# A change to a kernel

A Trainium2 kernel in raw Bass. Each change is traced through the code before it is run; then its result is given, and at the end why.

## The inputs

From the reference program:

~~~python
D_MODEL = 1024
BATCH = 1
SEQ = 512
DEPTH = 1
N_META = 16
EPS = 1e-6
NEG = -1e30
M_HEADS = 8
M_DQK = 64
M_DV = 128
M_CHUNK = 64
A_HEADS = 8
A_NOPE = 128
A_ROPE = 64
A_DV = 128
Q_LORA = 256
KV_LORA = 128
ROPE_THETA = 10000.0
Q_BLOCK = 128
N_EXPERTS = 32
TOP_K = 4
D_FF = 1024
SWIGLU_ALPHA = 1.702
SWIGLU_LIMIT = 7.0
MOE_BLOCK = 128
IN_SIZES = (M_HEADS * M_DQK, M_HEADS * M_DQK, M_HEADS * M_DV, M_HEADS * M_DV,
            2 * M_HEADS, 2 * M_HEADS, Q_LORA, KV_LORA, A_ROPE, 2 * D_MODEL)
D_IN = sum(IN_SIZES)
IN_OFFSETS = tuple(int(s) for s in np.cumsum(IN_SIZES)[:-1])
kernel_name = 'hybrid_mlstm_mla_moe_encoder'
_drawn_inputs = setup_inputs
def setup_inputs(seed: int = 0) -> dict:
    key = jax.random.key(seed)
    ks = jax.random.split(key, 22)
    f32 = jnp.float32
    def nrm(k, shape, scale):
        return jax.random.normal(k, shape, f32) * scale
    def gain(k, shape):
        return 1.0 + 0.02 * jax.random.normal(k, shape, f32)
    f_bias = jnp.linspace(3.0, 6.0, M_HEADS, dtype=f32)[None, None, :]
    return {
        'x': nrm(ks[0], (BATCH, SEQ, D_MODEL), 1.0),
        'meta_tokens': nrm(ks[1], (N_META, D_MODEL), 1.0),
        'norm_mix': gain(ks[2], (DEPTH, D_MODEL)),
        'w_in': nrm(ks[3], (DEPTH, D_MODEL, D_IN), D_MODEL ** -0.5),
        'm_b_i': nrm(ks[4], (DEPTH, 2, M_HEADS), 0.1),
        'm_b_f': f_bias + nrm(ks[5], (DEPTH, 2, M_HEADS), 0.1),
        'm_norm': gain(ks[6], (DEPTH, M_HEADS, M_DV)),
        'w_m_proj': nrm(ks[7], (DEPTH, M_HEADS * M_DV, D_MODEL), (M_HEADS * M_DV) ** -0.5),
        'a_w_uq': nrm(ks[8], (DEPTH, Q_LORA, A_HEADS, A_NOPE + A_ROPE), Q_LORA ** -0.5),
        'a_w_ukv': nrm(ks[9], (DEPTH, KV_LORA, A_HEADS, A_NOPE + A_DV), KV_LORA ** -0.5),
        'a_norm_q': gain(ks[10], (DEPTH, Q_LORA)),
        'a_norm_kv': gain(ks[11], (DEPTH, KV_LORA)),
        'w_a_proj': nrm(ks[12], (DEPTH, A_HEADS * A_DV, D_MODEL), (A_HEADS * A_DV) ** -0.5),
        'w_out': nrm(ks[13], (DEPTH, D_MODEL, D_MODEL), D_MODEL ** -0.5),
        'norm_ffn': gain(ks[14], (DEPTH, D_MODEL)),
        'w_router': nrm(ks[15], (DEPTH, D_MODEL, N_EXPERTS), D_MODEL ** -0.5),
        'b_router': nrm(ks[16], (DEPTH, N_EXPERTS), 0.01),
        'w1': nrm(ks[17], (DEPTH, N_EXPERTS, D_MODEL, 2 * D_FF), D_MODEL ** -0.5),
        'b1': nrm(ks[18], (DEPTH, N_EXPERTS, 2 * D_FF), 0.01),
        'w2': nrm(ks[19], (DEPTH, N_EXPERTS, D_FF, D_MODEL), D_FF ** -0.5),
        'b2': nrm(ks[20], (DEPTH, N_EXPERTS, D_MODEL), 0.01),
        'norm_final': gain(ks[21], (D_MODEL,)),
    }
def setup_inputs(seed=0):
    import zlib
    import numpy as np
    out = dict(_drawn_inputs(seed))
    spreads = {}
    factors = {'m_b_i': 22.425,
     'a_norm_q': 5.521,
     'a_norm_kv': 4.253,
     'b1': 21.918,
     'b2': 25.136,
     'norm_final': 7.527,
     'm_norm': 6.429,
     'norm_ffn': 2.782,
     'b_router': 3.472}
    for name, (base, spread) in spreads.items():
        noise = np.random.default_rng([zlib.crc32(name.encode()), seed]).standard_normal(out[name].shape)
        drawn = base * np.exp(spread * noise) if base else spread * noise
        out[name] = __import__('jax').numpy.asarray(drawn.astype(out[name].dtype))
    for name, factor in factors.items():
        out[name] = (out[name] * factor).astype(out[name].dtype)
    return out
~~~

## The kernel

This version passes the check below. Parts that the changes do not touch are left out, as marked.

~~~python
import numpy as np
from contextlib import ExitStack
import concourse.bass as bass
from concourse import mybir
F32 = mybir.dt.float32
BF16 = mybir.dt.bfloat16
I32 = mybir.dt.int32
ALU = mybir.AluOpType
ACT = mybir.ActivationFunctionType
AX = mybir.AxisListType
P = 128
D = 1024
KT = D // P
T = 512
META = 16
MT = T // P
TK = T + META
H = 8
PAIRS = H // 2
DQK, DV = 64, 128
NOPE, ROPE, ADV = 128, 64, 128
QL, KVL = 256, 128
E = 32
TOPK = 4
# ... lines 25 to 33 left out
CAP = 96
TT = CAP // 32
QR = D // 4
NQ = 18
# ... lines 38 to 45 left out
PLANES = TOPK
# ... lines 47 to 49 left out
K_ID, K_ONE, K_MF, K_MB, K_US, K_IO, K_EPS, K_HALF, K_QTR, K_SEL, K_KNO, K_KEY, K_RNK, K_ROW, K_KCOL, K_END = (
    0, 128, 256, 384, 512, 640, 672, 673, 674, 676, 708, 836, 868, 900, 932, 933)
def constant_tables():
# ... lines 53 to 74 left out
    pos = np.concatenate([np.arange(META, TK), np.arange(META)]).astype(np.float32)
# ... lines 76 to 79 left out
    row, other = 32 * (dim // 16) + H + dim % 16, (dim + half) % ROPE
# ... lines 81 to 87 left out
    pair = np.zeros((P, MT, TOPK, 2), np.float32)
# ... lines 89 to 109 left out
class Steps:
    def __init__(self, eng, sem, start=0, per=None):
        self.eng, self.sem, self.start, self.per, self.n = eng, sem, start, per, 0
    def did(self, ins):
        ins.then_inc(self.sem, 1)
        self.n += 1
    def settle(self):
        self.eng.wait_ge(self.sem, self.start + self.n)
    def alone(self, ins):
        self.did(ins)
        self.settle()
# ... lines 121 to 130 left out
def build(ctx, nc, x, meta, norm_mix, w_in, m_b_i, m_b_f, m_norm, w_m_proj, w_uq, w_ukv, a_norm_q,
# ... lines 132 to 135 left out
    def sem(name):
        return ctx.enter_context(nc.semaphore(name))
    def dram(name, shape, dt):
        return nc.dram_tensor(name, shape, dt, kind="Internal").ap()
    def view(t, at, *dims):
        n = 1
        for d in dims:
            n *= d
        v = t[:, at:at + n]
        if len(dims) == 2:
            v = v.rearrange("p (a b) -> p a b", a=dims[0])
        elif len(dims) == 3:
            v = v.rearrange("p (a b c) -> p a b c", a=dims[0], b=dims[1])
        return v
    ct = sb("ct", K_END)
    ident, ones = ct[:, K_ID:K_ID + P], ct[:, K_ONE:K_ONE + P]
    mask_f, mask_b = ct[:, K_MF:K_MF + P], ct[:, K_MB:K_MB + P]
    before = ct[:, K_US:K_US + P]
# ... lines 154 to 159 left out
    uT_sb = sb("uT_sb", KT * TK)
# ... lines 161 to 163 left out
    at_sb = sb("at_sb", H * T)
# ... lines 165 to 196 left out
    PS = ctx.enter_context(nc.psum_tensor("PS", [P, 8, BANK], F32))
# ... lines 198 to 205 left out
    junk2 = view(at_sb, 0, T)
    u_meta = view(at_sb, 3 * D, KT, 32)
# ... lines 208 to 226 left out
    wo_in, pe_h, h_out = map(sem, ("wo_in", "pe_h", "h_out"))
# ... lines 228 to 231 left out
    ints = sb("ints", 192 + TT * E + E, I32)
    ids_i = ints[:, 192 + TT * E:192 + TT * E + E]
    drow_i, over_i = ints[:, 0:16], ints[:, 16:16 + 2 * OVW + 1]
    drow_by = drow_i.rearrange("p (m k) -> p m k", m=MT)
    idx4, put4 = view(ints, 68, TT, E), view(ints, 192, TT, E)
    idx_g, idx_s = [ints[:, 164 + 3 * n:167 + 3 * n] for n in range(2)], [ints[:, 170 + 3 * n:173 + 3 * n] for n in range(2)]
    idx_ov = ints[:, 176:179]
    tabs = sb("tabs", 2 * TT * E + 2 * TT + 2 * MT * TOPK + 2 * TT * E)
    tab = view(tabs, 0, TT, E, 2)
    tab_ov = view(tabs, 2 * TT * E, TT, 2)
    AT_TOKEN = 2 * TT * E + 2 * TT + 2 * MT * TOPK
    token_of, plane_of = view(tabs, AT_TOKEN, TT, E), view(tabs, AT_TOKEN + TT * E, TT, E)
    pair = tabs[:, 2 * TT * E + 2 * TT:AT_TOKEN].rearrange("p (m k v) -> p m k v", m=MT, k=TOPK)
    b_r, top8, n_gt, thr, cnt, n_over, cum_over = col(E), col(MT, 8), col(MT), col(MT), col(E), col(E), col(E)
    perm_e = col(E)
    ov_e, ov_b, drow_f = col(OVW), col(OVW), col(MT, TOPK)
    gT = view(uT_sb, 2 * D, P)
    tab_e = view(uT_sb, 2 * D + 256, TT, 32, 2)
    key_row, above = view(uT_sb, 2 * D + 448, E), view(uT_sb, 2 * D + 480, E)
    short, ov_short = view(uT_sb, 2 * D + 512, E), view(uT_sb, 2 * D + 544, OVW)
    key_col, rank_col = view(uT_sb, 2 * D + 568, 1), view(uT_sb, 2 * D + 569, 1)
    above_all = view(uT_sb, 0, E, E)
    zeros = view(at_sb, 2 * D, D)
    waits_passed = sem("waits_passed")
    spare_zeroed = sem("spare_zeroed")
    gains_in, wr_in, b1f_in, b1_ready, b1_selected, xt_ready, xt_stored, pe_xt, xtT_ready, pe_lg = map(sem, (
        "gains_in", "wr_in", "b1f_in", "b1_ready", "b1_selected", "xt_ready", "xt_stored", "pe_xt", "xtT_ready", "pe_lg"))
    ex_in, ex_ready, sel_ready, pe_pos, pos_used, xtT0_ready, wrg_ready, rows_ready, table_ready, spare_in, placed, tab_in, idx4_ready = map(sem, (
        "ex_in", "ex_ready", "sel_ready", "pe_pos", "pos_used", "xtT0_ready", "wrg_ready", "rows_ready", "table_ready", "spare_in", "placed", "tab_in", "idx4_ready"))
    g_all_ready, pe_gT, gT_ready, pe_b2, sum_added = map(sem, ("g_all_ready", "pe_gT", "gT_ready", "pe_b2", "sum_added"))
    chunk_in = [sem(f"chunk_in{c}") for c in range(SLOTS)]
    xg_in, y_out = [[sem(f"{name}{n}") for n in range(2)] for name in ("xg_in", "y_out")]
    idx_ready, xgT_ready, w1_used, w2_used, pe_hid, hid_used = map(sem, (
        "idx_ready", "xgT_ready", "w1_used", "w2_used", "pe_hid", "hid_used"))
    g_ready, s_ready, act_ready, actT_ready, pe_y, y_ready = map(sem, (
        "g_ready", "s_ready", "act_ready", "actT_ready", "pe_y", "y_ready"))
# ... lines 268 to 281 stand in the diff
    def slot(n):
        return n * SLOT
    HALF = TK // 2
    w_misc = view(hm_sb, 0, KT, C_MISC)
    w_if = view(ring, slot(3), KT, P)
    perm = view(ring, slot(3) + KT * P, 2, P)
    un = view(ring, slot(4), 2, D)
    junk = view(ring, slot(5), SLOT)
    meta_sb = view(ring, slot(6), D)
    root = view(ring, slot(7), SLOT)
    zif, g_tmp, lf_hi = (view(mix_sb, (2 + n) * TK, TK) for n in range(3))
    li_row, lf_row, b_row = (view(at_sb, n * TK, TK) for n in range(3))
# ... lines 294 to 327 left out
    w_o = view(ring, slot(4), KT, D)
    xt_dram = dram("xt_dram", [T * 4, QR], F32)
    y_dram = dram("y_dram", [PLANES * T * 4, QR], F32)
    acc_dram = dram("acc_dram", [(T + SPARE) * 4, QR], F32)
# ... lines 332 to 334 left out
    y_by = y_dram.rearrange("(k m p c) n -> p k m (c n)", k=PLANES, m=MT, p=P)
    planes = [view(ring, slot(n), TOPK, D) for n in (8, 10, 4, 6)]
    w2_last = [view(ring, slot(n), 2, D) for n in range(4)]
    w2_last_pair = [view(ring, slot(2 * n), 2 * SLOT) for n in range(2)]
    y_over = view(at_sb, 0, TT, QR)
    tab_by = tab_dram.rearrange("(e q p) v -> e q p v", e=E, q=NQ)
# ... lines 341 to 347 left out
    gain_f, gain_l = view(at_sb, 0, D), view(at_sb, D, D)
    xt = view(hm_sb, 0, MT, D)
    xtT = [view(uT_sb, n * D, KT, P) for n in range(2)]
    sq_junk = view(uT_sb, KT * T - D, D)
    rt = [view(at_sb, 2 * D + n * MT * E, MT, E) for n in range(16)]
    (lg, gt, eq, eqn, sel, ex, rank, qn_r, drow, tmp_r) = rt[:10]
    selk, prod, prod_g = (view(at_sb, 2 * D + n * MT * E, TOPK, E) for n in range(10, 13))
# ... lines 355 to 364 stand in the diff
    xg = [view(mix_sb, n * TT * QR, TT, QR) for n in range(2)]
    xgT = [view(mix_sb, (2 + n) * TT * QR, KT, CAP) for n in range(2)]
    act_sb = view(mix_sb, 4 * TT * QR, TT, QR)
    actT = view(hm_sb, 0, KT, CAP)
    y_sb = [view(hm_sb, (1 + n) * TT * QR, TT, QR) for n in range(2)]
    s_sb, g_sb = view(hm_sb, 3 * TT * QR, TT, QR), view(hm_sb, 4 * TT * QR, TT, QR)
    hid_sb = view(low_sb, 0, TT, 2 * QR)
    l_sb = hid_sb[:, :, QR:2 * QR]
    b1_row = view(low_sb, TT * 2 * QR, 2 * QR)
# ... lines 374 to 381 left out
    w2_c = [view(ring, slot(CHUNK_SLOT[8 + c]), 2, D) for c in range(4)]
# ... lines 383 to 386 left out
    def group(pe, out, pairs):
        for n, (w, r) in enumerate(pairs):
            last = nc.tensor.matmul(out, w, r, start=n == 0, stop=n == len(pairs) - 1)
        return last
# ... lines 391 to 394 left out
    def passed(eng):
        eng.sem_inc(waits_passed, 1)
# ... lines 397 to 401 left out
    def _(sp):
# ... lines 403 to 406 left out
        sp.dma_start(ct[:, :], c_table).then_inc(const_in, 16)
# ... lines 408 to 454 left out
        for par in range(2):
            for n in range(2):
                sp.wait_ge(pe_g, 4 * PAIRS + 2 * par + n - 3)
                load_gates(par, n, (win, wap)[n], (C_G + D, 0)[n], par)
        sp.wait_ge(ao_ready, H + 1)
        sp.dma_start(w_o, wop).then_inc(wo_in, 16)
        with sp.Fori(1, KT // 2) as i:
            for par in range(2):
                for n in range(2):
                    sp.wait_ge(pe_g, i * 4 + (4 * PAIRS + 2 * par + n - 3))
                    passed(sp)
                    load_gates(par, n, (win, wap)[n], (C_G + D, 0)[n], i * 2 + par)
# ... lines 467 to 492 left out
        for c in range(4):
            load_w1(c, 0)
        def store_xt(m):
            sp.wait_ge(xt_ready, m + 1)
# ... lines 497 to 506 stand in the diff
        load_w2(1, 0)
        for k in range(KT):
            if k < KT - 1:
                sp.wait_ge(w1_used, k + 1)
# ... lines 511 to 513 left out
        sp.wait_ge(pos_used, IDS_KNOWN)
# ... lines 515 to 543 left out
        with sp.If(over > 0):
            sp.wait_ge(out_stored, 16 * MT)
            for m in range(MT):
                sp.dma_start(acc_rows[m * P:(m + 1) * P, :], xs[:, m, :]).then_inc(xt_stored, 16)
            sp.wait_ge(xt_stored, 32 * MT)
            with sp.Fori(0, over) as n:
# ... lines 550 to 552 left out
                for j in range(4):
                    sp.dma_start(tab_ov[32 * j:32 * j + 32], tab_by[bass.ds(expert, 1), bass.ds(first, TT), :, :].rearrange("e q p v -> p q (e v)")).then_inc(tabo_in, 16)
# ... lines 555 to 557 left out
            for m in range(MT):
                sp.dma_start(xs[:, m, :], acc_rows[m * P:(m + 1) * P, :]).then_inc(xt_stored, 16)
# ... lines 560 to 564 left out
    def _(pool):
        st = Steps(pool, pool_steps)
# ... lines 567 to 576 left out
        for n, m in enumerate(ORDER):
            r = P if m < MT else META
            pool.wait_ge(sumsq_x, n + 1)
            st.alone(nc.gpsimd.tensor_scalar(rstd[0:r, m:m + 1], ss[0:r, m:m + 1], 1.0 / D, EPS, ALU.mult, ALU.add))
# ... lines 581 to 587 left out
        st.settle()
        pool.sem_inc(pad_ready, 1)
        st.alone(nc.gpsimd.memset(zeros, 0.0))
        def clear_plane(k):
            pool.dma_start(y_by[:, bass.ds(k, 1), :, :].rearrange("p k m n -> p (k m) n"),
                           zeros.unsqueeze(1).broadcast_to([P, MT, D])).then_inc(spare_zeroed, 16)
# ... lines 594 to 618 left out
        st = Steps(pool, pool_steps, base_p)
        pool.dma_start(pair.rearrange("p m k v -> p (m k v)"), c_pair).then_inc(wr_in, 16)
# ... lines 621 to 626 left out
        pool.dma_start(tab_by.rearrange("e q p v -> e (q p v)"), c_spare).then_inc(spare_in, 16)
# ... lines 628 to 631 left out
        for n in range(3):
            st.alone(nc.gpsimd.tensor_copy(b1_low[:, :], b1_f[0:E, :]))
            nc.gpsimd.tensor_copy(b1_part[32 * n:32 * n + E, :], b1_low[:, :]).then_inc(b1_ready, 1)
            if n < 2:
                st.alone(nc.gpsimd.tensor_tensor(b1_f[0:E, :], b1_f[0:E, :], b1_low[:, :], ALU.subtract))
        pool.wait_ge(b1_ready, 3)
        for m in range(MT):
            pool.dma_start(b2_sb[E * m:E * m + E, :], b2).then_inc(wr_in, 16)
        def root_h(m):
            pool.wait_ge(sumsq_x, AT_H + m + 1)
            st.alone(nc.gpsimd.tensor_scalar(rstd[:, m:m + 1], ss[:, m:m + 1], 1.0 / D, EPS, ALU.mult, ALU.add))
            nc.gpsimd.tensor_tensor(rstd[:, m:m + 1], rstd[:, m:m + 1], half_col, ALU.pow).then_inc(rstd_ready, 1)
        def place(m):
            pool.wait_ge(rows_ready, m + 1)
            for k in range(TOPK):
                n = m * TOPK + k
                pool.indirect_dma_start(out=tab_dram, out_offset=bass.IndirectOffsetOnAxis(ap=drow_i[:, n:n + 1], axis=0),
                                        in_=pair[:, m, k, :], in_offset=None).then_inc(placed, 16)
        def gather(n, idx):
            for t in range(len(idx)):
                pool.indirect_dma_start(out=xg[n][:, t, :], out_offset=None, in_=xt_dram,
                                        in_offset=bass.IndirectOffsetOnAxis(ap=idx[t], axis=0),
                                        bounds_check=4 * T - 1, oob_is_err=False).then_inc(xg_in[n], 16)
# ... lines 655 to 657 left out
        for m in range(MT):
            if m == MT - 2:
                pool.wait_ge(pe_h, 2 * MT)
                for n in range(2):
# ... lines 662 to 675 stand in the diff
                                        in_=y_sb[n][:, t, :], in_offset=None,
                                        bounds_check=4 * PLANES * T - 1, oob_is_err=False).then_inc(y_out[n], 16)
        def add_rows(idx):
            for t in range(TT):
                pool.indirect_dma_start(out=acc_dram, out_offset=bass.IndirectOffsetOnAxis(ap=idx[:, t:t + 1], axis=0),
                                        in_=y_over[:, t, :], in_offset=None, compute_op=ALU.add).then_inc(y_out[0], 16)
        def gather_expert(i, r, at):
            n, g = r % 2, groups_at(i, r)
            e = i * PERIOD + r
            pool.wait_ge(xgT_ready, e - 1)
# ... lines 686 to 689 left out
            gather(n, [idx_g[n][:, t:t + 1] for t in range(g)])
# ... lines 691 to 701 left out
        for e in range(1, 4):
            if e >= 2:
                pool.wait_ge(xgT_ready, e - 1)
            gather(e % 2, [idx4[:, t, e:e + 1] for t in range(GROUPS[e])])
# ... lines 706 to 717 left out
        def root_end(m, n):
            pool.wait_ge(sumsq_x, AT_END + n * MT + m + 1)
            st.alone(nc.gpsimd.tensor_scalar(rstd[:, m:m + 1], ss[:, m:m + 1], 1.0 / D, EPS, ALU.mult, ALU.add))
# ... lines 721 to 724 left out
        with pool.If(over > 0):
            with pool.Fori(0, over) as n:
                pool.wait_ge(idx_ov_ready, n + 1)
                pool.wait_ge(y_out[0], n * 48 + PUTS)
                pool.wait_ge(xt_stored, 32 * MT)
                pool.wait_ge(y_out[1], PUTS)
                passed(pool)
                gather(0, [idx_ov[:, t:t + 1] for t in range(TT)])
# ... lines 733 to 738 left out
    def _(act):
        st = Steps(act, act_steps)
        with nc.allow_non_contiguous_dma(reason="a small vector turned to columns"):
            act.dma_start(g_mix, norm_mix.rearrange("(k p) -> p k", p=P)).then_inc(gain_in, 16)
        for n, m in enumerate(ORDER):
# ... lines 744 to 747 left out
            nc.scalar.activation(junk[0:r, 0:D], src, ACT.Square, accum_out=ss[0:r, m:m + 1]).then_inc(sumsq_x, 1)
# ... lines 749 to 753 left out
        nc.scalar.activation(g_tmp[64:128, :], g_tmp[64:128, :], ACT.Ln, bias=ct[64:128, K_ONE:K_ONE + 1]).then_inc(exp_out, 1)
# ... lines 755 to 771 left out
        def ml_pair(i, before):
# ... lines 773 to 791 left out
            for hh in range(2):
# ... lines 793 to 795 left out
                act.sem_inc(hss_ready, 1)
# ... lines 797 to 835 left out
        st = Steps(act, act_steps, base)
        def square(m):
            act.wait_ge(h_out, 2 * (m + 1))
# ... lines 839 to 848 left out
        def turned_gates(m):
            act.wait_ge(pe_gT, m + 1)
            nc.scalar.copy(gT[E * m:E * m + E, :], PS[E * m:E * m + E, 7, 0:P]).then_inc(gT_ready, 1)
# ... lines 852 to 854 left out
        square(1)
        for m in range(1, MT):
            if m < MT - 1:
                turned_gates(m - 1)
# ... lines 859 to 868 stand in the diff
            act.wait_ge(hid_used, e)
            nc.scalar.copy(b1_row, bank(B1_BANK)).then_inc(b1_copied, 1)
        def sigmoid(e, g):
            copied_b1(e)
            act.wait_ge(g_ready, e + 1)
            nc.scalar.activation(s_sb[:, 0:g], g_sb[:, 0:g], ACT.Sigmoid, scale=1.702).then_inc(s_ready, 1)
        def y_rows(e, g, dst, n, stored):
# ... lines 876 to 878 left out
            nc.scalar.copy(dst[:, 0:g], PS[:, Y_BANK:Y_BANK + g, 0:QR]).then_inc(y_ready, 1)
        def select(n, column):
            nc.scalar.copy(b1_sel[n][:, :], column.broadcast_to([P, 32])).then_inc(b1_selected, 1)
        act.sem_inc(y_ready, 1)
        act.wait_ge(pos_used, ORDER_KNOWN)
        for e in range(2):
            select(e, perm_e[:, e:e + 1])
        act.wait_ge(placed, 16 * MT * TOPK)
        act.dma_start(tab_e[0:E].rearrange("p q s v -> p (q s v)"), tab_by[:, 0:TT].rearrange("e q p v -> e (q p v)")).then_inc(tab_in, 16)
# ... lines 888 to 891 left out
        def expert_act(i, r, more=True):
            e = i * PERIOD + r
            sigmoid(e, groups_at(i, r))
            if more:
                select(r % 2, perm_e[:, bass.ds(e + 2, 1)])
# ... lines 897 to 915 left out
        with act.If(over > 0):
            with act.Fori(0, over) as n:
                act.wait_ge(pe_hid, n + E)
                select(0, ct[:, bass.ds(act.value_load(over_i[0:1, bass.ds(n, 1)], min_val=0, max_val=E - 1) + K_SEL, 1)])
                sigmoid(n + E, TT)
                y_rows(n + E, TT, y_over, 0, n * 48 + PUTS)
            act.wait_ge(xt_stored, 48 * MT)
# ... lines 923 to 926 left out
    def _(dve):
        st = Steps(dve, dve_steps)
# ... lines 929 to 973 left out
        for row, src, p0 in ((li_row, zif, 0), (lf_row, lf_hi, 64)):
# ... lines 975 to 989 left out
        dve.sem_inc(gates_ready, 1)
# ... lines 991 to 996 left out
        dve.sem_inc(gates_ready, 1)
# ... lines 998 to 1000 left out
        dve.sem_inc(low_used, 1)
# ... lines 1002 to 1008 left out
        dve.sem_inc(low_used, 1)
# ... lines 1010 to 1014 left out
        dve.sem_inc(low_used, 1)
        base = st.end()
        for s in (t_used, ao_ready, mix_ready):
            dve.sem_inc(s, 1)
        a_by = a_col.rearrange("p m (d g) -> p m d g", d=2)
        em_by = em_col.rearrange("p m (d g) -> p m d g", d=2)
        def ml_pair(i, before):
# ... lines 1022 to 1063 left out
            for hh in range(2):
# ... lines 1065 to 1077 left out
                dve.sem_inc(pv_used, 1)
# ... lines 1079 to 1091 left out
        with dve.Fori(0, PAIRS) as i:
# ... lines 1093 to 1114 left out
            def gate_mix(par):
                dve.wait_ge(pe_g, i * 4 + (2 * par + 2))
                st.settle()
# ... lines 1118 to 1143 left out
        with dve.Fori(0, KT // 2) as i:
            st = Steps(dve, dve_steps, i * (2 * DVE_MX) + base, 2 * DVE_MX)
            for par in range(2):
# ... lines 1147 to 1150 left out
                st.settle()
# ... lines 1152 to 1155 left out
        st = Steps(dve, dve_steps, base)
        V = nc.vector
        def add_h(m, c):
            dve.wait_ge(pe_h, 2 * m + c + 1)
            xo = xs[:, m, c * BANK:(c + 1) * BANK]
            V.tensor_tensor(xo, xo, bank(2 * (m % 2) + c), ALU.add).then_inc(h_out, 1)
# ... lines 1162 to 1164 left out
        def normed(m):
            dve.wait_ge(rstd_ready, AT_H + m + 1)
            dve.wait_ge(gains_in, 32)
            V.scalar_tensor_tensor(xt[:, m, :], xs[:, m, :], rstd[:, m:m + 1], gain_f, ALU.mult, ALU.mult).then_inc(xt_ready, 1)
        def choose(m):
# ... lines 1170 to 1175 left out
            st.did(V.tensor_scalar(gt[:, m, :], lg[:, m, :], top8[:, m, TOPK - 1:TOPK], None, ALU.is_gt))
            st.did(V.tensor_scalar(eq[:, m, :], lg[:, m, :], top8[:, m, TOPK - 1:TOPK], None, ALU.is_equal))
            st.settle()
            st.did(V.tensor_reduce(n_gt[:, one], gt[:, m, :], AX.X, ALU.add))
            st.did(V.tensor_tensor_scan(eqn[:, m, :], eq[:, m, :], tmp_r[:, m, :], 0.0, ALU.add, ALU.add))
            st.settle()
            st.alone(V.tensor_scalar(thr[:, one], n_gt[:, one], -1.0, TOPK + 0.5, ALU.mult, ALU.add))
            st.alone(V.scalar_tensor_tensor(eqn[:, m, :], eqn[:, m, :], thr[:, one], eq[:, m, :], ALU.is_lt, ALU.mult))
            V.tensor_tensor(sel[:, m, :], eqn[:, m, :], gt[:, m, :], ALU.add).then_inc(sel_ready, 1)
            dve.wait_ge(sel_ready, m + 1)
            st.alone(V.tensor_tensor_scan(ranked, sel[:, m, :], tmp_r[:, m, :], 0.0, ALU.add, ALU.add))
            st.did(V.tensor_tensor(ranked, ranked, sel[:, m, :], ALU.mult))
        def weigh(m):
            one, ranked = slice(m, m + 1), rank[:, m, :]
            dve.wait_ge(ex_ready, m + 1)
            st.alone(V.tensor_tensor(ex[:, m, :], ex[:, m, :], sel[:, m, :], ALU.mult))
            st.alone(V.tensor_reduce(n_gt[:, one], ex[:, m, :], AX.X, ALU.add))
            st.alone(V.reciprocal(n_gt[:, one], n_gt[:, one]))
            V.tensor_scalar(ex[:, m, :], ex[:, m, :], n_gt[:, one], None, ALU.mult).then_inc(g_all_ready, 1)
            st.alone(V.tensor_tensor(selk, ranked.unsqueeze(1).broadcast_to([P, TOPK, E]), choice_no, ALU.is_equal))
# ... lines 1196 to 1217 stand in the diff
            V.tensor_copy(drow_by[:, m, :], drow_f[:, m, :]).then_inc(rows_ready, 1)
        def add_b2(m, c):
            dve.wait_ge(pe_b2, MT * (1 - c) + m + 1)
            xo = xs[:, m, c * BANK:(c + 1) * BANK]
            V.tensor_tensor(xo, xo, bank(m), ALU.add).then_inc(sum_added, 1)
        st.did(V.memset(tmp_r, 0.0))
# ... lines 1224 to 1236 stand in the diff
                turned_h(m - 1)
            add_h(m, 0)
            if m >= 1:
                choose(m - 1)
                weigh(m - 1)
                normed(m - 1)
            add_h(m, 1)
            if m == MT - 1:
                turned_h(m)
            if m >= 1:
# ... lines 1247 to 1277 stand in the diff
            st.alone(V.tensor_scalar(plane, v, 1.0 / T, -(T - 1) / 2 / T, ALU.mult, ALU.add))
            st.alone(V.tensor_scalar(plane, plane, ROUND, -ROUND, ALU.add, ALU.add))
            st.alone(V.tensor_scalar(plane, plane, PLANES - 1.0, -float(T), ALU.min, ALU.mult))
            st.alone(V.tensor_tensor(of, v, plane, ALU.add))
        quarter = ct[:, K_QTR:K_QTR + 1]
        tokens(token_of, plane_of, tab[:, :, :, 0])
# ... lines 1284 to 1289 stand in the diff
        st.alone(V.tensor_scalar(short, short, FULL - 0.5, None, ALU.is_gt))
        st.alone(V.scalar_tensor_tensor(cnt, short, 32.0, cnt, ALU.mult, ALU.add))
        st.alone(V.tensor_scalar(n_over, cnt, 1.0 / CAP, -(1.0 + (CAP - 1) / 2) / CAP, ALU.mult, ALU.add))
        st.alone(V.tensor_scalar(n_over, n_over, ROUND, -ROUND, ALU.add, ALU.add))
# ... lines 1294 to 1299 left out
        st.settle()
# ... lines 1301 to 1303 left out
        st.alone(V.tensor_tensor(ov_cmp, ov_e.unsqueeze(2).broadcast_to([P, OVW, E]),
                                 expert_no.unsqueeze(1).broadcast_to([P, OVW, E]), ALU.is_equal))
# ... lines 1306 to 1310 left out
        st.settle()
        V.tensor_copy(over_i[:, 2 * OVW:2 * OVW + 1], cum_over[:, E - 1:E]).then_inc(table_ready, 1)
        def activate(e, g, rows, gates, following=None, before=None, at=0):
# ... lines 1314 to 1317 left out
            V.tensor_tensor(hid, PS[:, at:at + g, :], b1_row.unsqueeze(1).broadcast_to([P, g, 2 * QR]), ALU.add).then_inc(hid_used, 1)
            dve.wait_ge(hid_used, e + 1)
            V.tensor_scalar(gl, hid[:, :, 0:QR], 7.0, None, ALU.min).then_inc(g_ready, 1)
# ... lines 1321 to 1326 left out
            if following is not None:
                turned_x(*following)
# ... lines 1329 to 1343 left out
        for n in range(2):
            for t in range(GROUPS[E - 2 + n]):
                V.tensor_scalar(mine[n][:, t, :], token_no, token_of[:, t, E - 2 + n:E - 1 + n], None, ALU.is_equal).then_inc(mine_ready, 1)
        expert_dve(0, E - 1, False)
        adds = [2 * MT]
        def add_plane(m, k):
            V.tensor_tensor(xs[:, m, :], xs[:, m, :], planes[m][:, k, :], ALU.add).then_inc(sum_added, 1)
            adds[0] += 1
        def add_planes(ms):
            for m in ms:
                dve.wait_ge(x_tile_in[m], 32)
            for k in range(TOPK):
                for m in ms:
                    if k < BY_DVE[m]:
                        if k:
                            dve.wait_ge(sum_added, adds[0] + 1 - len(ms))
                        add_plane(m, k)
        def add_last(m):
            dve.wait_ge(pe_last, m + 1)
            dve.wait_ge(sum_added, adds[0])
            xo = xs[:, m, :].rearrange("p (j n) -> p j n", j=4)
            rows = PS[:, 4 * (m % 2):4 * (m % 2) + 4, 0:QR]
# ... lines 1366 to 1382 left out
        with dve.If(over > 0):
# ... lines 1384 to 1390 left out
            dve.wait_ge(xt_stored, 48 * MT)
# ... lines 1392 to 1394 left out
    def _(pe):
# ... lines 1396 to 1439 left out
        def sum_cq():
            pe.wait_ge(sq_ready, 3)
            group(pe, bank(3), [(ones, junk[:, TK + n * T:TK + (n + 1) * T]) for n in range(2)]).then_inc(pe_misc, 1)
        def turn_gates():
            pe.wait_ge(root_ready, 2)
            pe.wait_ge(gates_ready, 2)
            for m in range(MT):
                nc.tensor.transpose(PS[:, 3, m * 40:(m + 1) * 40], a_nat[0:40, META + m * P:META + (m + 1) * P], ident[0:40, 0:40])
                nc.tensor.transpose(PS[:, 3, 200 + m * 40:200 + (m + 1) * 40], em_nat[0:40, META + m * P:META + (m + 1) * P], ident[0:40, 0:40])
            nc.tensor.transpose(PS[:, 3, MT * 40:(MT + 1) * 40], a_rep[0:40, :], ident[0:40, 0:40]).then_inc(pe_misc, 1)
# ... lines 1450 to 1527 left out
        def att_start(i):
# ... lines 1529 to 1532 left out
            group(pe, bank(2), [(w_q[:, k, 2 * NOPE:2 * (NOPE + ROPE)], cqT[:, k, :]) for k in range(2)]).then_inc(pe_aq, 1)
# ... lines 1534 to 1545 left out
        def att_pair(i, filled=0):
# ... lines 1547 to 1564 left out
            def turn_p(m):
# ... lines 1566 to 1568 left out
                pair = pr[:, 2 * (m % 2):2 * (m % 2) + 2, :].rearrange("p a b -> p (a b)")
# ... lines 1570 to 1593 left out
            for hh in range(2):
# ... lines 1595 to 1598 left out
                group(pe, bank(4 + hh), vs).then_inc(pe_ao, 1)
# ... lines 1600 to 1607 left out
        with pe.Fori(0, KT // 2) as i:
            for par in range(2):
                for n in range(2):
# ... lines 1611 to 1616 left out
                    group(pe, bank(2 * par + n), [(w_f[par][n][:, k], src[:, k, :]) for k in range(KT)]).then_inc(pe_g, 1)
        pe.wait_ge(mix_ready, 2 * KT + 1)
        pe.wait_ge(wo_in, 16)
        def project(m, c, half):
            if half == 0 and m >= 2:
                pe.wait_ge(h_out, 2 * (m - 2) + c + 1)
# ... lines 1623 to 1626 left out
        def turn_h(m):
            pe.wait_ge(h_out, 2 * m + 2)
# ... lines 1629 to 1632 left out
        def logits(m):
            if m:
                pe.wait_ge(pos_used, m)
            pe.wait_ge(xtT0_ready, m + 1)
            pe.wait_ge(xtT_ready, m + 1)
            group(pe, PS[:, 6, 0:E], [(xtT[m % 2][:, k, :], w_r[:, k, :]) for k in range(KT)]).then_inc(pe_lg, 1)
        def positions(m):
            if m < MT - 1:
                pe.wait_ge(sel_ready, m + 1)
            for n in range(m):
                nc.tensor.matmul(PS[:, POS[m], E:2 * E], ones, sel[:, n, :], start=n == 0, stop=False)
            pe.wait_ge(sel_ready, m + 1)
            nc.tensor.matmul(PS[:, POS[m], E:2 * E], before, sel[:, m, :], start=m == 0, stop=True).then_inc(pe_pos, 1)
        def turn_gates(m):
            pe.wait_ge(g_all_ready, m + 1)
            if m:
                pe.wait_ge(gT_ready, m)
            nc.tensor.matmul(PS[E * m:E * m + E, 7, 0:P], ex[:, m, :], ident, start=True, stop=True).then_inc(pe_gT, 1)
        def bias2(c):
            for m in range(MT):
                nc.tensor.matmul(bank(m), gT[E * m:E * m + E, :], b2_sb[E * m:E * m + E, c * BANK:(c + 1) * BANK], start=True, stop=True).then_inc(pe_b2, 1)
        pe.wait_ge(wr_in, 128)
        pe.wait_ge(wrg_ready, 1)
        for m in range(MT):
            project(m, 0, 0)
            if m >= 2:
                turn_gates(m - 2)
# ... lines 1660 to 1662 left out
            if m >= 1:
                logits(m - 1)
            project(m, 1, 0)
            project(m, 1, 1)
# ... lines 1667 to 1688 stand in the diff
                pe.wait_ge(hid_used, e)
            pe.wait_ge(b1_copied, e)
            passed(pe)
            for j in range(4):
                last = nc.tensor.matmul(PS[32 * j:32 * j + 32, B1_BANK, :].rearrange("p (c n) -> p c n", c=2), b1_sel[n][:, :],
                                 b1_by[:, :, j * QR:(j + 1) * QR], start=True, stop=True)
            last.then_inc(pe_b1, 1)
        def up(e, n, k, g, at=0, pieces=4):
            if k % pieces == 0:
                pe.wait_ge(chunk_in[k], 16 if k % 2 else e * 16 + 16)
            for t in range(g):
                for j in range(4):
                    last = nc.tensor.matmul(PS[32 * j:32 * j + 32, at + t, :].rearrange("p (c n) -> p c n", c=2), xgT[n][:, k, 32 * t:32 * t + 32],
                                            w1_c[k][:, :, j * QR:(j + 1) * QR], start=k == 0, stop=k == KT - 1)
            last.then_inc(pe_hid if k == KT - 1 else w1_used, 1)
        def down(e, g, w2_in=w2_c, sems=(8, 10), landed=None):
            pe.wait_ge(actT_ready, e + 1)
            pe.wait_ge(y_ready, e + 1)
            for k in range(KT):
                if k % 4 == 0:
                    pe.wait_ge(chunk_in[sems[k // 4]], e * 16 + 16 if landed is None else landed)
                for t in range(g):
                    for j in range(4):
                        last = nc.tensor.matmul(PS[32 * j:32 * j + 32, Y_BANK + t, 0:QR], actT[:, k, 32 * t:32 * t + 32],
                                                w2_in[k // 2][:, k % 2, j * QR:(j + 1) * QR], start=k == 0, stop=k == KT - 1)
                if k % 2 == 1:
                    last.then_inc(pe_y if k == KT - 1 else w2_used, 1)
        def step(i, r, same_banks=True):
            e, n = i * PERIOD + r, r % 2
            pe.wait_ge(xgT_ready, e + 1)
            up_start(e, n, same_banks)
# ... lines 1720 to 1750 stand in the diff
        with nc.Fori(1, LAST_P, engines=[pe.engine], head_slot={pe.engine: 0}) as i:
            for r in range(PERIOD):
                step(i, r)
        step(0, E - 2)
        step(0, E - 1)
        def rows_of(m, n):
            for t in range(GROUPS[E - 2 + n]):
                for j in range(4):
                    r = slice(32 * j, 32 * j + 32)
                    last = nc.tensor.matmul(PS[:, 4 * (m % 2) + j, 0:QR], mine[n][r, t, m * P:(m + 1) * P], y_sb[n][r, t, :],
# ... lines 1761 to 1769 left out
        for m in range(MT):
# ... lines 1771 to 1776 left out
            for k in range(BY_DVE[m], TOPK):
                for j in range(4):
                    last = nc.tensor.matmul(PS[:, 4 * (m % 2) + j, 0:QR], ident, planes[m][:, k, j * QR:(j + 1) * QR],
                                            start=False, stop=k == TOPK - 1)
            last.then_inc(pe_last, 1)
        over = overflow(pe)
        with pe.If(over > 0):
            pe.wait_ge(last_added, MT)
            with pe.Fori(0, over) as n:
                pe.wait_ge(y_ready, n + (E + 1))
                pe.wait_ge(xgT_ready, n + (E + 1))
                up_start(n + E, 0)
# ... lines 1789 to 1793 left out
def kernel(**inputs):
# ... lines 1795 to 1803 left out
    out = nc.dram_tensor("out_dram", (T, D), F32, kind="ExternalOutput").ap()
    program(nc, *args, out)
    r = run_bass_kernel_spmd(nc, [{f"in_{n}": a for n, a in arrays.items()}], core_ids=[0])
    return r.results[0]["out_dram"].reshape(1, T, D)
~~~

## The check

Each version is built for the chip and then run in the instruction-level simulator with its race detector on. The run must end, and the outputs must be finite and agree with the reference within bounds. A version can fail by a data race, a semaphore race, a deadlock, NaN or inf, wrong values, a read of memory that it has not written, or a refusal by the build. The simulator fills memory that was never written with NaN and refuses most reads of bytes that still belong to an earlier tile. The race detector takes semaphore waits and drains, with what follows from them, as order. Queue order serves between TensorE's matmuls and transposes, except in the row-tile case below; on another engine it does not order a compute instruction's write after an earlier compute instruction's read, whatever the distance. It also counts as data races, when nothing orders them, two engines on one PSUM bank and 32-partition quadrant, reads included; two matmuls from different row tiles of one tiling mode into one bank and quadrant; and two Pool instructions in which different Q7 cores both read or both write the same 16 partitions, the cores being counted from each operand's start partition. A wait on an engine's compute instruction covers its earlier compute instructions. Most reads of SBUF or PSUM bytes last written under another tensor's name are refused, padding included.

## Change 1, to the kernel above

~~~diff
--- before.py
+++ after.py
@@ -268,14 +268,14 @@
     tabo_in, idx_ov_ready = sem("tabo_in"), sem("idx_ov_ready")
     pe_b1, b1_copied = sem("pe_b1"), sem("b1_copied")
     expert_steps = sem("expert_steps")
-    tab0_in, mine0_ready = sem("tab0_in"), sem("mine0_ready")
+    mine0_ready = sem("mine0_ready")
     BY_DVE = [3, 2, 2, 3]
     ROWS0_DONE, TOTALS_DONE, IDS_DONE, TABLE_DONE = MT + 1, MT + 2, MT + 3, MT + 4
     TOTALS_READ, ORDER_KNOWN, IDS_KNOWN = MT + 1, MT + 2, MT + 3
     PUTS, GATHERS = 16 * sum(GROUPS[0:E - 2:2]), 16 * sum(GROUPS[0::2])
     assert PUTS == 16 * sum(GROUPS[1:E - 2:2]) and GATHERS == 16 * sum(GROUPS[1::2])
     ROWS_ALL = sum(GROUPS)
-    POS = [6, 6, 6, 0]
+    POS = [6, 6, 6, 3]
     B1_BANK, Y_BANK = 7, 4
     token_in, mine_ready, pe_last, last_added = map(sem, ("token_in", "mine_ready", "pe_last", "last_added"))
     out_ready, out_stored = sem("out_ready"), sem("out_stored")
@@ -355,10 +355,9 @@
     ov_cmp, ov_tmp = view(uT_sb, 0, OVW, E), view(uT_sb, D, OVW, E)
     b2_sb = view(low_sb, 1024, D)
     FREE = 2 * D + 13 * MT * E
-    slot_no, mine0, tab0 = view(at_sb, FREE, TT, 32), view(at_sb, FREE + 96, 2, CAP), view(at_sb, FREE + 288, TT, 2)
-    less_spare, base0, row0, key0, rest0 = (view(at_sb, FREE + 294 + 4 * n, 3) for n in range(5))
-    token1 = view(at_sb, FREE + 316, 2, 2)
-    idx0 = ints[:, 179:182]
+    slot_no, mine0 = view(at_sb, FREE, TT, 32), view(uT_sb, 2 * D + 600, MT, CAP)
+    key0 = view(at_sb, FREE + 294, MT)
+    xg0_bank = PS[:, 0:TT, 0:QR]
     token_no = view(uT_sb, 0, T)
     mine = [view(uT_sb, T + n * TT * T, TT, T) for n in range(2)]
     end_junk = view(mix_sb, 0, D)
@@ -497,10 +496,6 @@
             sp.dma_start(xt_rows[m * P:(m + 1) * P, :], xt[:, m, :]).then_inc(xt_stored, 16)
         for m in range(MT - 1):
             store_xt(m)
-            if m == 1:
-                sp.wait_ge(placed, 16 * 2 * TOPK)
-                for j in range(4):
-                    sp.dma_start(tab0[32 * j:32 * j + 32], tab_by[0:1, 0:TT, :, :].rearrange("e q p v -> p q (e v)")).then_inc(tab0_in, 16)
         sp.wait_ge(pe_h, 2 * MT)
         load_w2(0, 0)
         store_xt(MT - 1)
@@ -662,14 +657,9 @@
                     st.did(nc.gpsimd.memset(xg[n], 0.0))
             if m >= 1 and m < MT - 1:
                 root_h(m + 1)
-            if m == 2:
-                pool.wait_ge(tab0_in, 64)
-            if m == MT - 1:
-                pool.wait_ge(xt_stored, 16 * MT)
-                pool.wait_ge(idx4_ready, 1)
-                gather(0, [idx0[:, t:t + 1] for t in range(TT)])
             place(m)
-        pool.wait_ge(idx4_ready, 2)
+        pool.wait_ge(xt_stored, 16 * MT)
+        pool.wait_ge(idx4_ready, 1)
         def put_rows(n, idx, g):
             for t in range(g):
                 pool.indirect_dma_start(out=y_dram, out_offset=bass.IndirectOffsetOnAxis(ap=idx[:, t:t + 1], axis=0),
@@ -859,10 +849,10 @@
                 turned_h(m)
             else:
                 turned_h(m)
-                turned_gates(m - 1)
             exp_gates(m)
             if m < MT - 1:
                 square(m + 1)
+        turned_gates(MT - 2)
         turned_gates(MT - 1)
         def copied_b1(e):
             act.wait_ge(pe_b1, e + 1)
@@ -1196,22 +1186,21 @@
             dve.wait_ge(g_all_ready, m + 1)
             st.alone(V.tensor_tensor(prod_g, selk, ex[:, m, :].unsqueeze(1).broadcast_to([P, TOPK, E]), ALU.mult))
             st.did(V.tensor_reduce(pair[:, m, :, 1], prod_g, AX.X, ALU.add))
-        def first_rows():
-            V_ = PS[:, 5, 0:2 * TT].rearrange("p (t v) -> p t v", t=TT)
+        def turned_x(n, gathers, g):
+            dve.wait_ge(xg_in[n], gathers - 16 * TT if n == 0 else gathers)
+            V.transpose(xgT[n].rearrange("p k (t c) -> p t k c", t=TT)[:, 0:g], xg[n].rearrange("p t (c k) -> p t k c", k=KT)[:, 0:g]).then_inc(xgT_ready, 1)
+        def turned_first():
             dve.wait_ge(pe_pos, ROWS0_DONE)
-            st.alone(V.tensor_tensor(row0, V_[:, :, 1], less_spare, ALU.mult))
-            st.alone(V.tensor_tensor(row0, row0, base0, ALU.add))
-            V.scalar_tensor_tensor(idx0, V_[:, :, 0], 4.0, row0, ALU.mult, ALU.add).then_inc(idx4_ready, 1)
+            V.transpose(xgT[0].rearrange("p k (t c) -> p t k c", t=TT), xg0_bank.rearrange("p t (c k) -> p t k c", k=KT)).then_inc(xgT_ready, 1)
         def slots_of(m):
             dve.wait_ge(pe_pos, m + 1)
             pos = PS[:, POS[m], E:2 * E]
-            if m >= 2:
-                st.alone(V.scalar_tensor_tensor(key0[:, 0:1], pos[:, 0:1], 1.0, sel[:, m, 0:1], ALU.add, ALU.mult))
-                V.tensor_scalar(mine0[:, m - 2, :], slot_no.rearrange("p t c -> p (t c)"), key0[:, 0:1], None, ALU.is_equal).then_inc(mine0_ready, 1)
+            st.alone(V.scalar_tensor_tensor(key0[:, m:m + 1], pos[:, 0:1], 1.0, sel[:, m, 0:1], ALU.add, ALU.mult))
+            V.tensor_scalar(mine0[:, m, :], slot_no.rearrange("p t c -> p (t c)"), key0[:, m:m + 1], None, ALU.is_equal).then_inc(mine0_ready, 1)
             V.scalar_tensor_tensor(drow[:, m, :], expert_no, float(32 * NQ), pos, ALU.mult, ALU.add).then_inc(pos_used, 1)
             dve.wait_ge(pos_used, m + 1)
             if m == MT - 1:
-                first_rows()
+                turned_first()
                 weigh(m)
             st.alone(V.tensor_tensor(prod, selk, drow[:, m, :].unsqueeze(1).broadcast_to([P, TOPK, E]), ALU.mult))
             st.alone(V.tensor_reduce(drow_f[:, m, :], prod, AX.X, ALU.add))
@@ -1224,13 +1213,6 @@
         dve.wait_ge(wr_in, 128)
         for t in range(TT):
             st.did(V.tensor_scalar(slot_no[:, t, :], expert_no, 32.0 * t + 1, None, ALU.add))
-        st.did(V.memset(token1, 1.0))
-        st.did(V.scalar_tensor_tensor(rest0[:, 0:1], ct[:, K_QTR:K_QTR + 1], -32.0, pair[:, 0, 0, 0:1], ALU.mult, ALU.add))
-        st.settle()
-        for n in range(2):
-            st.did(V.tensor_copy(token1[:, n, 0:1], pair[:, 2 + n, 0, 0:1]))
-        for t in range(TT):
-            st.did(V.tensor_scalar(less_spare[:, t:t + 1], rest0[:, 0:1], -4.0, -4.0 * (PLANES * T + 32 * t), ALU.mult, ALU.add))
         st.settle()
         for m in range(MT):
             if m >= 1:
@@ -1247,31 +1229,23 @@
                 slots_of(m - 1)
         last = MT - 1
         normed(last)
-        dve.wait_ge(tab0_in, 64)
-        st.did(V.tensor_scalar(base0, tab0[:, :, 0], 4.0, ct[:, K_QTR:K_QTR + 1], ALU.mult, ALU.add))
         choose(last)
         slots_of(last)
         dve.wait_ge(pe_pos, TOTALS_DONE)
-        st.did(V.tensor_copy(cnt, PS[:, 6, 2 * E:3 * E]))
-        st.did(V.scalar_tensor_tensor(key_row, PS[:, 6, 2 * E:3 * E], 32.0, ct[:, K_KEY:K_KEY + E], ALU.mult, ALU.add))
-        st.did(V.scalar_tensor_tensor(key_col, PS[:, 6, 3 * E:3 * E + 1], 32.0, ct[:, K_KCOL:K_KCOL + 1], ALU.mult, ALU.add))
+        st.did(V.tensor_copy(cnt, PS[:, 3, 2 * E:3 * E]))
+        st.did(V.scalar_tensor_tensor(key_row, PS[:, 3, 2 * E:3 * E], 32.0, ct[:, K_KEY:K_KEY + E], ALU.mult, ALU.add))
+        st.did(V.scalar_tensor_tensor(key_col, PS[:, 3, 3 * E:3 * E + 1], 32.0, ct[:, K_KCOL:K_KCOL + 1], ALU.mult, ALU.add))
         st.settle()
         dve.sem_inc(pos_used, 1)
         st.alone(V.tensor_scalar(above, key_row, key_col, None, ALU.is_gt))
         st.alone(V.tensor_reduce(rank_col, above, AX.X, ALU.add))
         dve.wait_ge(pos_used, TOTALS_READ)
         V.tensor_scalar(perm_e, ct[:, K_RNK:K_RNK + E], rank_col, None, ALU.is_equal).then_inc(pos_used, 1)
-        def turned_x(n, gathers, g):
-            dve.wait_ge(xg_in[n], gathers)
-            V.transpose(xgT[n].rearrange("p k (t c) -> p t k c", t=TT)[:, 0:g], xg[n].rearrange("p t (c k) -> p t k c", k=KT)[:, 0:g]).then_inc(xgT_ready, 1)
         dve.wait_ge(pe_pos, IDS_DONE)
         dve.wait_ge(pos_used, ORDER_KNOWN)
         V.tensor_copy(ids_i[0:E, :], PS[0:E, 0, 0:E]).then_inc(pos_used, 1)
-        turned_x(0, 48, TT)
         for m in range(MT):
             add_b2(m, 1)
-        for m in range(MT):
-            add_b2(m, 0)
         dve.wait_ge(pe_pos, TABLE_DONE)
         st.alone(V.tensor_copy(tab, PS[:, 3, 0:2 * TT * E].rearrange("p (t v e) -> p t e v", t=TT, v=2)))
         def tokens(of, plane, v, st=st):
@@ -1284,6 +1258,8 @@
         st.did(V.tensor_scalar(put4, tab[:, :, :, 0], 4.0, quarter, ALU.mult, ALU.add))
         st.settle()
         V.tensor_scalar(idx4, token_of, 4.0, quarter, ALU.mult, ALU.add).then_inc(idx4_ready, 1)
+        for m in range(MT):
+            add_b2(m, 0)
         turned_x(1, 48, TT)
         st.alone(V.tensor_tensor(above_all, key_row.unsqueeze(1).broadcast_to([P, E, E]), key_row.unsqueeze(2).broadcast_to([P, E, E]), ALU.is_gt))
         st.alone(V.tensor_reduce(short, above_all, AX.X, ALU.add))
@@ -1667,22 +1643,27 @@
             if m >= 1:
                 positions(m - 1)
         last = MT - 1
+        def rows_first(m):
+            pe.wait_ge(xt_ready, m + 1)
+            pe.wait_ge(mine0_ready, m + 1)
+            for t in range(TT):
+                for j in range(4):
+                    row = nc.tensor.matmul(xg0_bank[32 * j:32 * j + 32, t, :], mine0[:, m, 32 * t:32 * t + 32], xt[:, m, j * QR:(j + 1) * QR],
+                                           start=m == 0, stop=m == last)
+            return row
         turn_h(last)
+        logits(last)
+        rows_first(0)
+        rows_first(1)
+        positions(last)
+        rows_first(2)
+        rows_first(last).then_inc(pe_pos, 1)
         turn_gates(last - 1)
-        logits(last)
-        positions(last)
-        pe.wait_ge(mine0_ready, 2)
-        for t in range(TT):
-            for n in range(2):
-                for j in range(4):
-                    row = nc.tensor.matmul(PS[32 * j:32 * j + 32, 5, 2 * t:2 * t + 2], mine0[:, n, 32 * t:32 * t + 32], token1[:, n, :], start=n == 0, stop=n == 1)
-        row.then_inc(pe_pos, 1)
         pe.wait_ge(pos_used, MT)
-        group(pe, PS[:, 6, 2 * E:3 * E], [(ones, sel[:, n, :]) for n in range(MT)])
+        group(pe, PS[:, 3, 2 * E:3 * E], [(ones, sel[:, n, :]) for n in range(MT)])
         for j in range(4):
-            totals = group(pe, PS[E * j:E * j + E, 6, 3 * E:3 * E + 2], [(sel[:, n, :], ones[:, 0:2]) for n in range(MT)])
+            totals = group(pe, PS[E * j:E * j + E, 3, 3 * E:3 * E + 2], [(sel[:, n, :], ones[:, 0:2]) for n in range(MT)])
         totals.then_inc(pe_pos, 1)
-        turn_gates(last)
         def up_start(e, n, same_banks=True):
             pe.wait_ge(b1_selected, e + 1)
             if same_banks:
@@ -1720,31 +1701,33 @@
             for k in range(KT):
                 up(e, n, k, groups_at(i, r), pieces=PIECES.get(i * PERIOD + r, 4) if isinstance(i, int) else 4)
             down(e - 1, groups_at(i, r - 1))
-        pe.wait_ge(h_out, 2 * MT)
-        pe.wait_ge(pos_used, ORDER_KNOWN)
-        nc.tensor.matmul(PS[0:E, 0, 0:E], ct[0:E, K_ROW:K_ROW + E], perm_e[0:E, :], start=True, stop=True).then_inc(pe_pos, 1)
-        pe.wait_ge(gT_ready, MT)
-        pe.wait_ge(pos_used, IDS_KNOWN)
-        bias2(1)
         pe.wait_ge(xtT_ready, MT)
         pe.wait_ge(xtT0_ready, MT)
-        pe.wait_ge(idx4_ready, 1)
-        pe.wait_ge(b1_ready, 3)
-        up_start(0, 0, False)
         pe.wait_ge(xgT_ready, 1)
         for k in range(KT):
             up(0, 0, k, TT, Y_BANK, PIECES[0])
             if k == 1:
+                turn_gates(last)
+                pe.wait_ge(pos_used, ORDER_KNOWN)
+                nc.tensor.matmul(PS[0:E, 0, 0:E], ct[0:E, K_ROW:K_ROW + E], perm_e[0:E, :], start=True, stop=True).then_inc(pe_pos, 1)
+            if k == 2:
+                pe.wait_ge(gT_ready, MT)
+                pe.wait_ge(pos_used, IDS_KNOWN)
+                bias2(1)
+            if k == 3:
+                pe.wait_ge(b1_ready, 3)
+                up_start(0, 0, False)
                 pe.wait_ge(sum_added, MT)
-                bias2(0)
-            if k == 2:
-                pe.wait_ge(sum_added, 2 * MT)
                 pe.wait_ge(tab_in, 16)
                 for j in range(4):
                     for t in range(TT):
                         for v in range(2):
                             row = nc.tensor.matmul(PS[32 * j:32 * j + 32, 3, (2 * t + v) * E:(2 * t + v + 1) * E], tab_e[0:E, t, :, v], perm_e[0:E, :], start=True, stop=True)
                 row.then_inc(pe_pos, 1)
+            if k == 5:
+                pe.wait_ge(idx4_ready, 1)
+                bias2(0)
+        pe.wait_ge(sum_added, 2 * MT)
         step(0, 1, False)
         for r in range(2, PERIOD):
             step(0, r)
~~~

### Trace

1. Hunks in order.
   - Semaphore `tab0_in` goes, and `POS[3]` moves from bank 0 to bank 3.
   - `mine0` moves to `uT_sb` at 2D+600 with MT blocks. `key0` becomes MT columns at FREE+294. `xg0_bank` is banks 0 to 2, columns 0:256. `token1`, `idx0`, `base0`, `row0`, `rest0` and `less_spare` go.
   - SP loses its `placed` wait and the `tab0` loads.
   - Pool loses the gather for expert 0, and its `idx4_ready` wait drops from 2 to 1.
   - ACT runs `turned_gates(2)` after `exp_gates(3)`.
   - DVE replaces `first_rows` with `turned_first`, subtracts 48 in `turned_x` for n = 0, reads totals in bank 3, and moves `add_b2(m, 0)` after `idx4`.
   - PE adds `rows_first` and moves gates, ids, bias, b1 and table work between the `up` pieces.

2. Space. `mine0` is 4*96 = 384 words, at 2648 to 3032 of `uT_sb`. `key_col` and `rank_col` end at 2D+570 = 2618, and `sq_junk` starts at 4096-1024 = 3072. `xtT` ends at 2048. `uT_sb` holds 8*528 = 4224. FREE = 2048+1664 = 3712, so `slot_no` is 3712 to 3808 and `key0` 4006 to 4010, inside 4096. `mine[1]` (2048 to 3584) overlaps `mine0`, but DVE writes it at the end, after its own `dve.wait_ge(pe_pos, ROWS0_DONE)`, which covers the PE reads. The old uT readers on PE precede `pe_h`, for which DVE waits in `add_h`. The placements on left-out lines cannot be checked.

3. Is the arithmetic of the direct gather right? `key0` = (pos+1)*sel and `slot_no[t, c]` = 32t+c+1, so slot 0 matches 1 and slot 95 matches 96. An unselected token gives key 0 and matches nothing; pos 96 and above is left to overflow. The matmul into `xg0_bank[32j:32j+32, t]` takes `mine0[:, m, 32t:32t+32]` against quarter j of `xt`. The old gather put row 4*token+j on those partitions, which is the same layout. Empty slots become 0, as the memset plus bounds skip made them.

4. Accumulation. For each (t, j), m = 0 has `start=True`, which clears bank t in quadrant j only; m = 1, 2, 3 add. Between these calls `positions(last)` writes bank 3, while `logits(last)` came earlier in bank 6. Nothing clears bits in banks 0 to 2. K is 128 everywhere here, so only column tiles differ.

5. Are banks 0 to 3 free at that point? `add_h(2, ·)` reads banks 0 and 1, and `add_h(3, ·)` reads 2 and 3. `turn_h(last)` waits for `h_out` 8 before any of the new writes, so all eight reads are finished.

6. Waits of `rows_first`. Calls 0 and 1 need `mine0_ready` 1 and 2, which come from `slots_of(0)` and `slots_of(1)` in the DVE loop, whose `pe_pos` 1 and 2 were issued in the PE loop. Call 2 needs 3, from `slots_of(2)`. Call 3 needs `xt_ready` 4 (`normed(last)` precedes `choose(last)`) and `mine0_ready` 4, which DVE gives after `pe_pos` 4, and `positions(last)` is already issued. `rows_first(last)` then makes 5 = ROWS0_DONE. No cycle.

7. Bank 3: DVE reads `pos` for `key0` and `drow` before `pos_used` 4, and PE waits for `pos_used` MT before writing totals. Totals raise `pe_pos` to 6, and DVE reads `PS[:, 3, ...]` and settles before `pos_used` 5. `bias2(1)` reaches bank 3 only after IDS_KNOWN, 7. The whole-bank bit clear by the totals harms no open group.

8. `turned_first` reads PSUM on DVE. The four-dimensional view (t stride 512, k 1, c 8) has the same form as the one from `xg`, fp32 in and out. The Trainium skill lets VectorE read PSUM at any dtype, and a single instruction may read several banks. PE next writes bank 0 at k == 1, after `xgT_ready` 1. In between it writes only banks 7, 3, and 4 to 6.

9. `up(0, ...)` now starts early in banks 4 to 6. `xtT_ready` and `xtT0_ready` at MT close the `turned_h` reads. Could ACT still read logits in bank 6? The body of `exp_gates` is left out. The old totals wrote bank 6 after `pos_used` 4, also ahead of `weigh(last)` and its `ex_ready` wait, so a PSUM read there would already have been unordered. The logits read in `choose` precedes `xgT_ready` on DVE.

10. Gates. PE `turn_gates(2)` needs `gT_ready` 2, from the ACT loop at m = 2. ACT copies it after `exp_gates(3)`. `turn_gates(3)` at k == 1 needs `g_all_ready` 4, from `weigh(3)`, which runs after `turned_first` and needs `ex_ready` 4 from ACT, issued before ACT stops on `pe_gT` 3. That resolves. k == 2 waits for `gT_ready` 4.

11. k == 1 gives ids, `pe_pos` 7, then DVE gives `pos_used` 7. k == 2 runs `bias2(1)`, and DVE adds to `sum_added` 4. k == 3 waits for `b1_selected` (ACT, after `pos_used` 6), `sum_added` 4 and `tab_in` (ACT, after `placed` 256). Pool's `place(3)` needs `rows_ready` 4, given before DVE waits for totals. The table makes 8. k == 5 waits for `idx4_ready` 1, which DVE gives before `add_b2(m, 0)`. Then `sum_added` 8 releases `step(0, 1)`. Row tiles: `bias2` at bank 3 and the table matmul meet only with DVE's read and a PE wait between them. The `up` groups stay open in 4 to 6, and none of the inserted writes touches those banks. Bank 7 is free for `up_start` after `gT_ready` 4.

12. Does `b1_row` overwrite b2? `b1_row` is `low_sb` 1536 to 2048, the c = 1 half of `b2_sb`, read by `bias2(1)` before `pe_b1`. `bias2(0)` reads 1024 to 1536, which `hid_sb` overwrites only after `pe_hid` at k = 7.

13. The removed gather also carried the `xt_stored` order. `g_sb` lies at 3072 of `hm_sb`, over `xt`. DVE now reaches `activate` after `turned_x(1, 48, TT)`, whose `xg_in[1]` follows Pool's `wait_ge(xt_stored, 16 * MT)`. ACT's `s_sb` follows `g_ready`. The order survives by another path.

14. `xgT[0]` in `mix_sb` was ordered through Pool; now `pe_pos` 5 covers the PE reads of mix, and `rstd_ready` covers Pool's earlier b1 work.

15. Counts. `xg_in[0]` lacks exactly the 48 that `turned_x` subtracts; expert 2 is the first user of `xg[0]`, which was zeroed and then settled by `root_h`'s `st.alone`. Its gather waits for `xgT_ready` 1, and `turned_first` supplies that. `idx4_ready` has one increment and every printed wait asks for 1. Waits on left-out lines cannot be checked.

16. No fault was found in the printed lines. The riskiest new access is `turned_first` reading banks 0 to 2 and releasing `up(0)`; `pe.wait_ge(xgT_ready, 1)` closes it on the PE side and `dve.wait_ge(pe_pos, ROWS0_DONE)` on the DVE side. The remaining risk sits in left-out placements and in the `exp_gates` body. The forecast is a pass.

Verdict before the run: it passes the check (chance of passing: 80 in 100).

### Result

The version passed the check.

## Why change 1 passed

A near version failed with a data race:

~~~text
PsumBankConflict: PSUM bank conflict (core 0): PE WRITE(PS) and the earlier DVE READ(PS) both use PSUM bank 3, partitions 0-31, and nothing orders them: the earlier instruction is DVE instruction #693 and engine PE is only synchronized with DVE instructions through #692.
Prior Instruction I-2983 : DVE TensorScalarPtr out=[dt.float32@at_sb_set+3168:[[4096, 128], [1, 32]]] in=[dt.float32@ct_set+640:[[933, 128], [1, 32]], 576, dt.float32@PS_set+1568:[[4096, 128], [1, 32]]] op0=AluOpType.mult reverse0=False op1=AluOpType.add reverse1=False apply_transpose=False is_tensor_scalar_addr=False is_scalar_tensor_tensor=True is_tensor_tensor_scan=False negate_second_output=False  update:S[pos_used]++1
[cut]
~~~

From that version to this one:

~~~diff
--- before.py
+++ after.py
@@ -659,5 +659,4 @@
                 root_h(m + 1)
             place(m)
-        pool.sem_inc(xg_in[0], 16 * TT)
         pool.wait_ge(xt_stored, 16 * MT)
         pool.wait_ge(idx4_ready, 1)
@@ -1189,5 +1188,5 @@
             st.did(V.tensor_reduce(pair[:, m, :, 1], prod_g, AX.X, ALU.add))
         def turned_x(n, gathers, g):
-            dve.wait_ge(xg_in[n], gathers)
+            dve.wait_ge(xg_in[n], gathers - 16 * TT if n == 0 else gathers)
             V.transpose(xgT[n].rearrange("p k (t c) -> p t k c", t=TT)[:, 0:g], xg[n].rearrange("p t (c k) -> p t k c", k=KT)[:, 0:g]).then_inc(xgT_ready, 1)
         def turned_first():
@@ -1661,4 +1660,5 @@
         rows_first(last).then_inc(pe_pos, 1)
         turn_gates(last - 1)
+        pe.wait_ge(pos_used, MT)
         group(pe, PS[:, 3, 2 * E:3 * E], [(ones, sel[:, n, :]) for n in range(MT)])
         for j in range(4):
@@ -1702,5 +1702,4 @@
                 up(e, n, k, groups_at(i, r), pieces=PIECES.get(i * PERIOD + r, 4) if isinstance(i, int) else 4)
             down(e - 1, groups_at(i, r - 1))
-        pe.wait_ge(pos_used, MT)
         pe.wait_ge(xtT_ready, MT)
         pe.wait_ge(xtT0_ready, MT)
~~~

The riskiest place is bank 3, which the change gives to two jobs. `POS = [6, 6, 6, 3]` puts the last positions there, and the totals now go to `PS[:, 3, 2 * E:3 * E]`. DVE reads `pos` from that bank when it forms `drow[:, 3]`. PE may write the totals only after that read, and `pe.wait_ge(pos_used, MT)` directly before the totals `group` ensures it, because the fourth `pos_used` increment sits on that very `drow` instruction.

The near version lacked the wait there and had it only before the `xtT_ready` wait, after the totals. Its message names the read: input PS_set+1568 = 3*512 + 32, output at_sb_set+3168 = 2048 + 8*128 + 3*32, which is `drow` for m = 3, with `update:S[pos_used]++1`. PE was synchronized only through #692. That is likely the `mine0` comparison just before, waited on through `mine0_ready` 4 in `rows_first(last)`. The PE write is not named by line; it is likely the first totals matmul.

The deciding rule is in the check and the PSUM page: two engines need an order on one bank and quadrant even for disjoint columns. The move of the first gather onto PE also holds: `dve.wait_ge(pe_pos, ROWS0_DONE)` orders the read of banks 0 to 2, and `pe.wait_ge(xgT_ready, 1)` holds back their next writes.

The trace in hindsight. The forecast was right. Step 7 decided it: it names the `drow` read and the wait `pos_used` MT before the totals, exactly the pair on which the near version failed. Step 16 ranked banks 0 to 2 as riskier, while the near failure lay in bank 3.

No step of the trace is shown false by the printed lines.

Step 9 rested on the left-out body of `exp_gates`, and step 2 left some placements open. Step 14 is partly a guess, since Pool's order through `rstd_ready` is not traced line by line. The pass settles these doubts for the simulator only; nothing was run on a chip.

To carry over. When a PSUM result moves into a bank that another engine still reads, check that the writer's wait covers the last read of that bank (by its increment or that of a later compute instruction of the same engine), not only an earlier instruction of that engine, and that the wait stands before the first write.
